# A change to a kernel

A Trainium2 kernel in raw Bass. Each change is traced through the code before it is run; then its result is given, and at the end why.

## The inputs

From the reference program:

~~~python
D_MODEL = 2048
BATCH = 1
SEQ = 128
DEPTH = 1
DEC_BATCH = 1
DEC_SEQ = 128
PAST_LEN = 128
GRID_W = 64
GLA_W = D_MODEL // 2
CONV_W = D_MODEL - GLA_W
GLA_HEADS = 4
DV_HEAD = GLA_W // GLA_HEADS
DK_HEAD = DV_HEAD // 2
GLA_DK = GLA_HEADS * DK_HEAD
GATE_RANK = 16
GATE_TAU = 16.0
CHUNK = 64
CONV_K = 31
N_EXPERTS = 16
N_GROUPS = 4
EXPERTS_PER_GROUP = N_EXPERTS // N_GROUPS
TOP_K = 2
MOE_FF = D_MODEL // 2
EXPERT_BLOCK = 128
DEEPNORM_ALPHA = (2 * DEPTH) ** 0.25
DEEPNORM_BETA = (8 * DEPTH) ** -0.25
EPS = 1e-5
V_START = 2 * GLA_DK
V_END = V_START + GLA_W
SPLIT_POINTS = (GLA_DK, 2 * GLA_DK, V_END, V_END + GLA_W, V_END + GLA_W + GATE_RANK, V_END + GLA_W + 2 * GATE_RANK)
IN_COLS = SPLIT_POINTS[-1] + 2 * CONV_W
kernel_name = 'hybrid_gla_conformer_moe_diffusion_step'
~~~

The reference program's inputs, by name, type and shape:

~~~text
x_prompt: float32 [1, 128, 2048]
x_sample: float32 [1, 128, 2048]
state_gla: float32 [1, 1, 2, 4, 128, 256]
c: float32 [1, 2048]
c_ctx: float32 [2048]
w_mod: float32 [1, 2048, 12288]
b_mod: float32 [1, 12288]
w_in: float32 [1, 2048, 5152]
w_gate_up: float32 [1, 2, 16, 512]
b_gate: float32 [1, 2, 512]
gla_norm_g: float32 [1, 1024]
w_dw: float32 [1, 31, 1024]
b_dw: float32 [1, 1024]
conv_ln_g: float32 [1, 1024]
conv_ln_b: float32 [1, 1024]
w_out: float32 [1, 2048, 2048]
ln1_g: float32 [1, 2048]
ln1_b: float32 [1, 2048]
ln2_g: float32 [1, 2048]
ln2_b: float32 [1, 2048]
w_router: float32 [2048, 16]
b_router: float32 [16]
w_e_gate: float32 [1, 16, 2048, 1024]
w_e_up: float32 [1, 16, 2048, 1024]
w_e_down: float32 [1, 16, 1024, 2048]
~~~

## The kernel

This version passes the check below. Parts that the changes do not touch are left out, as marked.

~~~python
from contextlib import ExitStack
import concourse.bass as bass
from concourse import mybir
ALU = mybir.AluOpType
ACT = mybir.ActivationFunctionType
F32 = mybir.dt.float32
I32 = mybir.dt.int32
U32 = mybir.dt.uint32
AX = mybir.AxisListType
P = 128
G = 2
D = 2048
KT = D // P
BANK = 512
NQ = D // BANK
HEADS, DK, DV = 4, 128, 256
HALF = 64
CAP = 128
ONE, TWO = 32, 64
# ... lines 20 to 22 left out
RANK = 16
NE, NGRP, PER = 16, 4, 4
# ... lines 25 to 30 left out
SLOTS = 8
DEEP = 16
SHARE = (2, 4, 6, 7, 9, 11, 13, 14)
UNIT = 2048
SEG_UNITS = KT
PASS_UNITS = 8
PASSES_IN = 5
PASS_COL = (4128, 3104, 0, 1024, 2048)
Z_COL = 3072
ZPARTS = 3
GATE_BANKS = {1: (1, 2), 0: (2, 3)}
U_BANKS = (5, 6, 0, 5)
BACK_BANKS = ((6, 0), (1, 7))
SUM_BANK = 4
# ... lines 45 to 51 stand in the diff
NPAIR = (NSTEP + 1) // 2
C_ID, C_INCF, C_RESTF, C_INCB, C_RESTB, C_BEFORE, C_ONES, C_IOTA, C_SEL = [P * i for i in range(9)]
C_SUM = C_SEL + 8 * P
C_KEY = C_SUM + 2
C_J = C_KEY + 32
C_EXP = C_J + 16 * MAX_EXTRA
C_OFF = C_EXP + NSTEP + 1
C_END = C_OFF + NSTEP + 1
def hybrid_step(nc, x_prompt, x_sample, state_gla, c, c_ctx, w_mod, b_mod, w_in, w_gate_up, b_gate,
                gla_norm_g, w_dw, b_dw, conv_ln_g, conv_ln_b, w_out, ln1_g, ln1_b, ln2_g, ln2_b,
                w_router, b_router, w_e_gate, w_e_up, w_e_down, table, pos,
                y_prompt, y_sample, new_state):
    with ExitStack() as ctx:
# ... lines 65 to 69 left out
        ps = [ctx.enter_context(nc.psum_tensor(f"bank{i}", [P, BANK], F32)) for i in range(8)]
        ring = sb("ring", [P, SLOTS, UNIT])
        xres = sb("xres", [P, G, D])
        hT = sb("hT", [P, KT, G * P])
        arena = sb("arena", [P, 5 * 2048])
        work = sb("work", [P, 10720])
        const = sb("const", [P, C_END])
# ... lines 77 to 82 left out
        small = sb("small", [P, 64])
        stats = sb("stats", [P, G, NQ, 6])
        rt = sb("rt", [P, 14, 32])
        extra = sb("extra", [P, 4, NE * MAX_EXTRA])
        quarters = sb("quarters", [P, NE])
        steps = sb("steps", [P, 5, NSTEP + 2], I32)
# ... lines 89 to 98 left out
        modrow = part(late, 0, 4, BANK)
# ... lines 100 to 130 left out
        segacc = part(work, 0, G, D)
        segrow = part(work, 3072, BANK)
        seg5acc = part(arena, 0, G, D)
# ... lines 134 to 148 left out
        wsel = part(work, 10240, G, CAP)
        fold = part(work, 10496, TWO)
        wselT = sb("wselT", [P, G, P])
        ident = const[:, C_ID:C_ID + P]
        incl = [const[:, C_INCF:C_INCF + P], const[:, C_INCB:C_INCB + P]]
        rest = [const[:, C_RESTF:C_RESTF + P], const[:, C_RESTB:C_RESTB + P]]
        places = const[:, C_INCF:C_INCF + 4 * P]
        sel = const[:, C_BEFORE:C_BEFORE + G * P].rearrange("p (g s) -> p g s", g=G)
        ln2_rows = const[0:2 * KT, C_IOTA:C_IOTA + P]
        before = const[:, C_BEFORE:C_BEFORE + P]
        ones = const[:, C_ONES:C_ONES + P]
        iota = const[:, C_IOTA:C_IOTA + P]
        g2q = const[:, C_SEL:C_SEL + G * BANK].rearrange("p (g n) -> p g n", g=G)
        key4 = const[:, C_KEY:C_KEY + 32]
        def buffer(sl):
# ... lines 164 to 167 left out
            if sl < SLOTS + 6:
                half = sl - SLOTS - 4
                return hT[:, KT // 2 * half:KT // 2 * (half + 1), :].rearrange("p k t -> p (k t)")
            return late[:, UNIT * (sl - SLOTS - 6):UNIT * (sl - SLOTS - 5)]
        slot = [sem(f"slot{i}") for i in range(DEEP)]
        used = sem("weights_used")
# ... lines 174 to 186 left out
        seg_out, seg_add, seg_dve = [sem(n) for n in ("seg_out", "seg_added", "seg_evacuated")]
        g1_acc, g1_ps, g1_add, col_one = [sem(n) for n in ("g1_products", "g1_sum_ps", "g1_added", "one_columns")]
        g2_sum = sem("g2_sum_ps")
# ... lines 190 to 201 left out
        m_ev, half_out, ln_v, ln_s, xn_rdy, h2_rdy, h2T_ps, h2T_v, h2T_s, lg_ps, lgT_ps, lgT_rdy, quarters_rdy = [sem(n) for n in (
# ... lines 203 to 206 left out
        dch, ach = sem("dve_chain"), sem("act_chain")
        st_sel, st_gath, st_wTp, st_wN, st_xv, st_cmb, st_add, st_gain = [sem(n) for n in (
# ... lines 209 to 211 left out
        places_rdy, g2_row, g2_in, g2q_in, ln2_ps = [sem(n) for n in (
# ... lines 213 to 217 left out
        wmod2, win2, wout2 = w_mod[0], w_in[0], w_out[0]
# ... lines 219 to 222 left out
        def seg_slice(q):
            return slice(32 * q, 32 * q + 32)
        def for_steps(eng, one, two, four):
            eng.wait_ge(tab_rdy, 1)
            with nc.Fori(0, NSTEP, 1, engines=bass.OrderedEngineSet([eng.engine]), head_slot={eng.engine: 0}) as t:
                go = eng.value_load(steps[0:1, 3, bass.ds(t, 1)], min_val=0, max_val=1)
                with eng.If(go > 0):
                    size = eng.value_load(steps[0:1, 1, bass.ds(t, 1)], min_val=1, max_val=3)
# ... lines 231 to 243 left out
        def _(sp):
            n = 0
            by_pe, by_dve = [], []
            def unit(dst, src, dve_unit=False):
                nonlocal n
                if n >= SLOTS:
                    if n - SLOTS in by_dve:
                        sp.wait_ge(g1_acc, G * (by_dve.index(n - SLOTS) + 1))
                    else:
                        sp.wait_ge(used, by_pe.index(n - SLOTS) + 1)
                (by_dve if dve_unit else by_pe).append(n)
                sp.dma_start(dst, src).then_inc(slot[n % SLOTS], 16)
                n += 1
            def segment(s, kts=range(KT)):
                for kt in kts:
                    unit(ring[:, n % SLOTS, :], wmod2[kt * P:(kt + 1) * P, s * D:(s + 1) * D],
                         s == 2 or s == 5 and kt < SEG5_DVE)
# ... lines 261 to 266 left out
            def wide_pass(w, col, us=range(PASS_UNITS), seg=None, kt0=0):
                for i, u in enumerate(us):
                    unit(ring[:, n % SLOTS, :].rearrange("p (i n) -> p i n", i=2),
                         w[u * 256:(u + 1) * 256, col:col + 1024].rearrange("(i p) n -> p i n", i=2))
                    if seg is not None:
                        segment(seg, [kt0 + i])
            for qb in range(NQ):
                first_mod(qb)
                wide_pass(win2, PASS_COL[0], (2 * qb - 1, 2 * qb) if qb else (0,))
            wide_pass(win2, PASS_COL[0], (7,))
            for p in range(1, PASSES_IN):
                wide_pass(win2, PASS_COL[p], seg=(None, 2, 2, 3, None)[p], kt0=8 * ((p - 1) % 2))
# ... lines 279 to 286 stand in the diff
                    if i < 16:
                        stack = w_e_gate if i % 2 == 0 else w_e_up
                        src = stack[0, e, r * 256:(r + 1) * 256, :].rearrange("(p i) n -> p (i n)", i=2)
                    else:
                        src = w_e_down[0, e, (i - 16) * P:(i - 15) * P, :]
                    if i >= 16:
# ... lines 293 to 300 stand in the diff
                        sp.wait_ge(lgT_ps, 2)
                    elif i == SLOTS + 6:
                        sp.wait_ge(g2_row, 32)
                    sp.dma_start(buffer(slot_of(i)), src).then_inc(slot[slot_of(i)], 16)
            for t in range(NE):
                expert(t, t % NGRP * PER + t // NGRP, t == 0)
            sp.wait_ge(tab_rdy, 2)
            with sp.Fori(0, MAX_EXTRA) as j:
                go = sp.value_load(steps[0:1, 3, bass.ds(j + NE, 1)], min_val=0, max_val=1)
                eo = sp.value_load(steps[0:1, 0, bass.ds(j + NE, 1)], min_val=0, max_val=NE - 1)
                with sp.If(go > 0):
                    expert(j + NE, eo)
        @block.gpsimd
        def _(pool):
# ... lines 315 to 317 left out
            def gates(g):
                for d in range(2):
                    pool.wait_ge(gate_out, 4 * (1 - g) + 2 * d + 2)
                    nc.gpsimd.tensor_tensor(gg[:, g, d, :], gg[:, g, d, :], grelu[:, d, :], ALU.add).then_inc(gate_rdy, 1)
            def add_segment(s):
                pool.wait_ge(seg_out, 1)
                nc.gpsimd.tensor_tensor(modrow[:, s - 2, :], modrow[:, s - 2, :], segrow, ALU.add).then_inc(seg_add, 1)
# ... lines 325 to 330 left out
            pool.wait_ge(xn_rdy, 2)
            pool.wait_ge(s_lnb, 32)
            pool.wait_ge(tab_rdy, 2)
            for g in range(G):
                nc.gpsimd.tensor_tensor(xres[:, g, :], xres[:, g, :], lng, ALU.mult).then_inc(pch, 1)
            for g in range(G):
                pool.wait_ge(pch, g + 1)
                nc.gpsimd.tensor_tensor(xres[:, g, :], xres[:, g, :], lnb, ALU.add).then_inc(x1_rdy, 1)
            for g in range(G):
                pool.wait_ge(x1_rdy, g + 1)
                nc.gpsimd.tensor_scalar(xres[:, g, :], xres[:, g, :], ALPHA, None, ALU.mult).then_inc(pch, 1)
        @block.scalar
        def _(act):
            n = 0
            def link(ins):
                nonlocal n
                n += 1
                ins.then_inc(ach, 1)
                act.wait_ge(ach, n)
# ... lines 350 to 352 left out
            act.dma_start(ident, table[:, C_ID:C_ID + P]).then_inc(s_ident, 16)
            act.wait_ge(s_cond, 32)
            nc.scalar.activation(rows[0:32, :], rows[0:32, :], ACT.Silu).then_inc(silu_c, 1)
            act.dma_start(xres[:, 0, :], x_prompt[0]).then_inc(s_x[0], 16)
# ... lines 357 to 360 left out
            act.dma_start(const[:, C_SUM:C_SUM + 2], table[:, C_SUM:C_SUM + 2]).then_inc(s_sum, 16)
            act.dma_start(xres[:, 1, :], x_sample[0]).then_inc(s_x[1], 16)
# ... lines 363 to 370 left out
            act.dma_start(const[:, P:C_SEL], table[:, P:C_SEL]).then_inc(s_const, 16)
            act.dma_start(const[:, C_SUM + 2:C_END], table[:, C_SUM + 2:C_END]).then_inc(s_const, 16)
# ... lines 373 to 376 left out
            for g in range(G):
                act.dma_start(modrow[g:97 + g:32, :, :], mod_rows[:, 2:6, :]).then_inc(s_bmod, 16)
            for i, w in enumerate((ln1_g, ln1_b)):
                for g in range(G):
                    act.dma_start(lnrow[g:97 + g:32, i, :], w[0].rearrange("(q j) -> q j", q=NQ)).then_inc(s_ln, 16)
            for d in range(2):
                for r in range(ZPARTS):
                    at = 32 * r + RANK * d
                    act.dma_start(wgu[at:at + RANK, d, :], w_gate_up[0, d]).then_inc(s_wgu, 16)
            act.dma_start(wgu[32 * ZPARTS:32 * ZPARTS + 1, :, :], b_gate).then_inc(s_wgu, 16)
            def evac(p, dst, func):
                act.wait_ge(used, pass_end(p))
                for g in range(G):
                    for hf in range(2):
                        nc.scalar.activation(dst[:, g, hf * BANK:(hf + 1) * BANK],
                                             ps[pass_bank(p, 2 * g + hf)][:, :], func).then_inc(ev[p], 1)
# ... lines 393 to 399 left out
            nc.scalar.copy(tapT[:, :, :], ps[7][:, 0:256].rearrange("p (c k) -> p c k", c=CC)).then_inc(tap_rdy, 1)
            act.wait_ge(z_ps, 1)
            nc.scalar.copy(zT[0:32 * ZPARTS, :], ps[7][0:32 * ZPARTS, 256:512]).then_inc(z_ev, 1)
# ... lines 403 to 416 left out
            act.wait_ge(used, pass_end(3) + 1)
            nc.scalar.copy(segrow, ps[7][:, :]).then_inc(seg_out, 1)
            for g in range(G):
                act.wait_ge(back_var, g + 1)
                nc.scalar.activation(small[:, 32 + g:33 + g], small[:, 51 + 2 * g:52 + 2 * g], ACT.Sqrt,
                                     bias=small[:, 63:64]).then_inc(back_sd, 1)
            act.wait_ge(gate_rdy, 4)
            evac(4, rs, ACT.Silu)
            def keep(place, signal):
                for g in range(G):
                    act.dma_start(scratch[place, g].rearrange("(q j) -> q j", q=NQ),
                                  modrow[g:97 + g:32, place, :]).then_inc(signal, 16)
# ... lines 429 to 433 left out
            for gi, g in enumerate((1, 0)):
# ... lines 435 to 463 left out
                nc.scalar.activation(small[:, 16 + 4 * g:20 + 4 * g], small[:, 4 * g:4 * g + 4], ACT.Sqrt,
                                     bias=small[:, 63:64], scale=1.0 / DV).then_inc(o_sq, 1)
            act.wait_ge(fin_rdy, 8)
            act.dma_start(new_state[0, 0].rearrange("d h k v -> k d h v"), s0).then_inc(state_out, 16)
            act.wait_ge(o_rdy, 8)
            act.wait_ge(cT_ps, 4)
            act.wait_ge(g1_row, 32)
            broadcast(g1b, 0, g1_in)
            act.wait_ge(row2, 1)
            keep(1, mod2_row)
            keep(2, mod2_row)
            act.wait_ge(state_out, 16)
# ... lines 476 to 496 stand in the diff
                                     bias=small[:, 44 + g:45 + g], accum_out=small[:, 48 + g:49 + g]).then_inc(lexp, 1)
            act.wait_ge(g2_row, 32)
            for g in range(G):
                for q in range(NQ):
                    act.dma_start(g2q[32 * q:32 * q + 32, g, :],
                                  scratch[3, g, q * BANK:(q + 1) * BANK].partition_broadcast(32)).then_inc(g2q_in, 16)
            act.wait_ge(places_rdy, 1)
            act.dma_start(ln2_rows[0:KT, :], r128(ln2_g[0])).then_inc(s_ln2, 16)
            act.dma_start(ln2_rows[KT:2 * KT, :], r128(ln2_b[0])).then_inc(s_ln2, 16)
            act.wait_ge(x1_rdy, 2)
            broadcast(g2b, 3, g2_in)
            def up_done(t):
                act.wait_ge(used, t * STEP_UNITS + (PE_UNITS + 16))
            def down_done(t):
                act.wait_ge(used, t * STEP_UNITS + (PE_UNITS + 24))
            def one(t):
                up_done(t)
                nc.scalar.copy(hs[:, 0, :], ps[0][:, :]).then_inc(bk_a, 1)
                act.wait_ge(bk_hTp, t * 2 + 1)
                nc.scalar.activation(gate32, ps[2][:, 0:256], ACT.Silu).then_inc(bk_a, 1)
            def two(t):
# ... lines 518 to 520 left out
                nc.scalar.copy(yf[:, 0:BANK], ps[1][:, :]).then_inc(bk_y, 2)
            def four(t):
                up_done(t)
                for hf in range(2):
                    nc.scalar.activation(hs[:, hf, :], ps[hf][:, :], ACT.Silu).then_inc(bk_a, 1)
                down_done(t)
                for q in range(2):
                    nc.scalar.copy(yf[:, q * BANK:(q + 1) * BANK], ps[2 + q][:, :]).then_inc(bk_y, 1)
            for_steps(act, one, two, four)
            for g in range(G):
                act.wait_ge(t_var, g + 1)
                nc.scalar.activation(small[:, 40 + g:41 + g], small[:, 37 + 2 * g:38 + 2 * g], ACT.Sqrt,
                                     bias=small[:, 63:64]).then_inc(t_sd, 1)
            y_out = (y_prompt, y_sample)
            for i in range(4):
                g, hf = divmod(i, 2)
                cs = slice(hf * D // 2, (hf + 1) * D // 2)
                act.wait_ge(t_out[g], 2 * hf + 2)
                act.dma_start(y_out[g][0, :, cs], xres[:, g, cs]).then_inc(out_s, 16)
            act.wait_ge(out_s, 64)
        @block.tensor
        def _(pe):
            n = 0
            mm = nc.tensor.matmul
            tr = nc.tensor.transpose
            def arrive():
                pe.wait_ge(slot[n % SLOTS], 16 * (n // SLOTS + 1))
            pe.wait_ge(s_ident, 16)
            pe.wait_ge(silu_c, 1)
            tr(ps[7][:, 0:32], rows[0:32, :], ident[0:32, 0:32]).then_inc(cond_ps, 1)
            def seg_units(bank, kts, first=0, end=KT):
                nonlocal n
                for kt in kts:
                    arrive()
                    for q in range(NQ):
                        last = mm(ps[bank][seg_slice(q), :], condT[:, kt, :],
                                  ring[:, n % SLOTS, q * BANK:(q + 1) * BANK], start=(kt == first), stop=(kt == end - 1))
                    last.then_inc(used, 1)
                    n += 1
# ... lines 560 to 562 left out
            def first_mod(qb):
                nonlocal n
                for s in range(2):
# ... lines 566 to 569 left out
                    for u in range(4):
# ... lines 571 to 574 left out
                        last.then_inc(used, 1)
# ... lines 576 to 602 left out
            def wide_pass(bank, us=range(PASS_UNITS), before=None, after=None):
                nonlocal n
                for u in us:
                    arrive()
                    for i in range(2):
                        kt = 2 * u + i
                        for k in range(4):
                            if before and kt == 0:
                                before(k)
                            g, hf = divmod(k, 2)
                            last = mm(ps[bank[k]][:, :], hT[:, kt, g * P:(g + 1) * P],
                                      ring[:, n % SLOTS, i * 1024 + hf * BANK:i * 1024 + (hf + 1) * BANK],
                                      start=(kt == 0), stop=(kt == KT - 1))
                    last.then_inc(used, 1)
                    n += 1
                    if after:
                        after(u)
# ... lines 620 to 718 left out
            def decays(gi, g):
# ... lines 720 to 731 left out
                for d in range(2):
                    mm(ps[4 + d][:, :], rest[d], gg[:, g, d, :], start=True, stop=True).then_inc(a_ps, 1)
# ... lines 734 to 789 left out
            pe.wait_ge(seg_dve, 1)
# ... lines 791 to 801 left out
            seg_units(0, range(12, 16))
            pe.wait_ge(o_rdy, 8)
            pe.wait_ge(fin_rdy, 8)
            for i in range(G * 8):
                g, kt = divmod(i, 8)
                last = tr(ps[2 + i // 4][:, (i % 4) * P:(i % 4 + 1) * P], vv[:, g, kt * P:(kt + 1) * P], ident)
                if i % 4 == 3:
                    last.then_inc(yT_ps, 1)
            pe.wait_ge(yT_ev, 4)
            wide_pass([0, 1, 2, 3], after=lambda u: skip_unit())
            def h2_transposed(g):
# ... lines 813 to 819 stand in the diff
                    last.then_inc(h2T_ps, 1)
# ... lines 821 to 828 stand in the diff
                last.then_inc(lgT_ps, 1)
            def logits_folded(g):
                pe.wait_ge(quarters_rdy, 1)
# ... lines 832 to 866 stand in the diff
            s_g = [rt[:, 8, 0:NE], rt[:, 8, NE:2 * NE]]
            mm(ps[5][:, 0:NE], before, s_g[0], start=True, stop=True)
            mm(ps[5][:, NE:2 * NE], before, s_g[1], start=True, stop=False)
            mm(ps[5][:, NE:2 * NE], ones, s_g[0], start=False, stop=True)
            mm(ps[5][:, 32:48], ones, s_g[0], start=True, stop=False)
            last = mm(ps[5][:, 32:48], ones, s_g[1], start=False, stop=True)
            last.then_inc(rk_ps, 1)
            def unit_in(t, i):
                sl = slot_of(i)
                pe.wait_ge(slot[sl], t * (32 if sl in SHARE else 16) +
# ... lines 877 to 885 left out
            def up(t, rows, place):
                pe.wait_ge(st_xv, t * 4 + 4)
                for i in range(16):
# ... lines 889 to 898 left out
                    for k in range(2):
                        kt = 8 * k + i // 2
                        for hf in range(2):
                            bank, at, chains = place(i % 2, k, hf)
# ... lines 903 to 905 left out
                    last.then_inc(used, 1)
                pe.wait_ge(st_sel, t + 2)
            def down(t, rows, weights, place):
                pe.wait_ge(bk_hT, t * 2 + 2)
                for i in range(FT):
                    w = unit_in(t, 16 + i)
                    for q in range(NQ):
                        bank, at = place(q)
# ... lines 914 to 916 left out
                    last.then_inc(used, 1)
            def one(t):
# ... lines 919 to 930 left out
                for j in range(G * NQ):
# ... lines 932 to 939 left out
                    mm(ps[j][:, :], wselT[r, g, :], yf[r, g * BANK:(g + 1) * BANK], start=True, stop=True).then_inc(st_cmb, 1)
# ... lines 941 to 956 left out
            def four(t):
                up(t, P, lambda s, k, hf: (2 * s + hf, 0, 1))
                gather_half(0)
                for hf in range(2):
                    pe.wait_ge(bk_v, t * 2 + hf + 1)
# ... lines 962 to 969 left out
                for j in range(G * NQ):
                    g, q = divmod(j, NQ)
                    mm(ps[j][:, :], wselT[:, g, :], yf[:, q * BANK:(q + 1) * BANK], start=True, stop=True).then_inc(st_cmb, 1)
            pe.wait_ge(st_sel, 1)
            gather_half(0)
            gather_half(1)
            pe.wait_ge(seg_dve, 3)
            pe.wait_ge(places_rdy, 1)
# ... lines 978 to 987 left out
        def _(dve):
            n = 0
            v = nc.vector
            def link(ins):
                nonlocal n
                n += 1
                ins.then_inc(dch, 1)
                dve.wait_ge(dch, n)
# ... lines 996 to 1000 left out
            def part_out(qb, s):
                dve.wait_ge(used, (10 * qb - 1 if qb else 0) + 4 * (s + 1))
# ... lines 1003 to 1007 left out
            def x_out(g):
                if g:
                    dve.wait_ge(s_x[1], 32)
                    v.tensor_tensor(xres[:, 1, :], xres[:, 1, :], posb, ALU.add).then_inc(xpos, 1)
# ... lines 1012 to 1021 left out
            v.tensor_scalar(bcol[:, 1], ps[6][:, 72:88].rearrange("p (a c) -> p a c", a=NQ),
                            1.0, None, ALU.add).then_inc(bcol_rdy, 1)
# ... lines 1024 to 1026 left out
            for qb in range(NQ):
# ... lines 1028 to 1030 left out
                v.tensor_tensor(modcol[:, :, qb], ps[6][:, 0:16].rearrange("p (s j c) -> p s j c", s=2, j=NQ),
                                bcol[:, :, qb].unsqueeze(3).broadcast_to([P, 2, NQ, G]), ALU.add).then_inc(col_rdy, 1)
                dve.wait_ge(col_rdy, qb + 1)
                for j in range(NQ):
                    kt = NQ * qb + j
                    v.tensor_scalar(hT[:, kt, 0:P], hT[:, kt, 0:P], modcol[:, 1, qb, j, 0:1], modcol[:, 0, qb, j, 0:1],
                                    ALU.mult, ALU.add).then_inc(h_dve, 1)
            link(v.memset(rt[:, 0:2, :], 0.0))
            link(v.memset(rt[:, 0, 0:1], 1.0))
            v.memset(rt[:, 1, 1:2], 1.0).then_inc(col_one, 1)
# ... lines 1041 to 1049 stand in the diff
                    if kt == 0:
                        last = v.tensor_scalar(acc[:, g, :], w, condT[:, kt, g:g + 1], None, ALU.mult)
                    else:
                        dve.wait_ge(g1_acc, made - 1)
                        last = v.scalar_tensor_tensor(acc[:, g, :], w, condT[:, kt, g:g + 1], acc[:, g, :],
                                                      ALU.mult, ALU.add)
                    last.then_inc(g1_acc, 1)
                    made += 1
            for kt in range(8):
                seg_product(kt)
            dve.wait_ge(used, pass_end(1))
            dve.wait_ge(xpos, 1)
            for i in range(4):
                g, hf = divmod(i, 2)
                dve.wait_ge(ev[0], i + 1)
                cs = slice(hf * BANK, (hf + 1) * BANK)
                v.tensor_tensor(uu[:, g, cs], ps[pass_bank(1, i)][:, :], sig[:, g, cs], ALU.mult).then_inc(ev[1], 1)
# ... lines 1067 to 1076 left out
            for c0 in range(0, CC, 2):
                for k in range(TAPS):
                    for cc in (c0, c0 + 1):
# ... lines 1080 to 1091 left out
                        if done == 180:
                            dve.wait_ge(s_bmod, 32)
                            dve.wait_ge(g1_ps, 1)
                            v.tensor_tensor(modrow[:, 0, :], ps[SUM_BANK][:, :], modrow[:, 0, :], ALU.add).then_inc(g1_add, 1)
            for g in range(G):
# ... lines 1097 to 1099 left out
                v.bn_aggr(small[:, 50 + 2 * g:52 + 2 * g], stats[:, g, 0:2, :]).then_inc(back_var, 1)
# ... lines 1101 to 1107 left out
            def segment_in(s, bank, units):
                dve.wait_ge(used, units)
                v.tensor_tensor(modrow[:, s - 2, :], ps[bank][:, :], modrow[:, s - 2, :], ALU.add).then_inc(seg_dve, 1)
            def gla(gi, g):
                for d in range(2):
# ... lines 1113 to 1117 left out
                    v.scalar_tensor_tensor(qTt[:, d], ps[6][:, :].rearrange("p (h t) -> p h t", h=HEADS), QSCALE,
                                           qTt[:, d], ALU.mult, ALU.mult).then_inc(a_rdy, 1)
                    dve.wait_ge(a_exp, 6 * gi + 3 * d + 2)
                    dve.wait_ge(a_ps, 6 * gi + 6)
                    v.tensor_tensor(kTt[:, d], ps[7][:, :].rearrange("p (h t) -> p h t", h=HEADS), kTt[:, d],
                                    ALU.mult).then_inc(a_rdy, 1)
                    dve.wait_ge(a_exp, 6 * gi + 3 * d + 3)
                    v.tensor_tensor(kdec[:, d, :], qk[:, g, 512:1024], kdec[:, d, :], ALU.mult).then_inc(a_rdy, 2)
# ... lines 1126 to 1133 left out
                if g == 1:
                    dve.wait_ge(s_s0, 16)
                    dve.wait_ge(cT_ps, 4)
                    for i in range(8):
                        d, h = i // 2 % 2, 2 * (i // 4) + i % 2
                        dve.wait_ge(kv_ps, i // 2 + 1)
                        v.scalar_tensor_tensor(smid[:, d, h, :], s0[:, d, h, :], decay[:, d, d, h:h + 1],
                                               ps[4 + 2 * d + h // 2][:, (i % 2) * DV:(i % 2 + 1) * DV],
                                               ALU.mult, ALU.add).then_inc(kv_ev, 1)
                else:
                    dve.wait_ge(kv_ev, 12)
                    for i in range(8):
                        d, h = i // 2 % 2, 2 * (i // 4) + i % 2
                        dve.wait_ge(kv2_ps, i // 2 + 1)
                        v.scalar_tensor_tensor(s0[:, d, h, :], smid[:, d, h, :], decay[:, d, 1 - d, h:h + 1],
                                               ps[4 + 2 * d + h // 2][:, (i % 2) * DV:(i % 2 + 1) * DV],
                                               ALU.mult, ALU.add).then_inc(fin_rdy, 1)
                dve.wait_ge(o_sq, gi + 1)
                link(v.reciprocal(small[:, 20 + 4 * g:24 + 4 * g], small[:, 16 + 4 * g:20 + 4 * g]))
                for h in range(HEADS):
                    v.scalar_tensor_tensor(vv[:, g, h * DV:(h + 1) * DV], ps[2 + h // 2][:, (h % 2) * DV:(h % 2 + 1) * DV],
                                           small[:, 20 + 4 * g + h:21 + 4 * g + h], rs[:, g, h * DV:(h + 1) * DV],
                                           ALU.mult, ALU.mult).then_inc(o_rdy, 1)
# ... lines 1157 to 1159 left out
            segment_in(4, 0, pass_end(4) + 8 + SEG_UNITS)
            for i in range(4):
                g, b = divmod(i, 2)
                dve.wait_ge(yT_ps, i + 1)
                v.tensor_tensor(hT[:, 4 * b:4 * b + 4, g * P:(g + 1) * P],
                                ps[2 + i][:, :].rearrange("p (k t) -> p k t", k=4),
                                gcol[:, 0, 4 * b:4 * b + 4].unsqueeze(2).broadcast_to([P, 4, P]), ALU.mult).then_inc(yT_ev, 1)
            dve.wait_ge(s_ln, 64)
            dve.wait_ge(seg_dve, 2)
            dve.wait_ge(seg_add, 1)
# ... lines 1170 to 1176 stand in the diff
                return row.rearrange("p (m i) -> p i m", i=2)
            def halves(row):
                return row.rearrange("p (i m) -> p i m", i=2)
            def evacuate(p, g):
                nonlocal n
                for hf in range(2):
                    q = 2 * p + hf
                    cs = slice(q * BANK, (q + 1) * BANK)
                    ins = v.tensor_tensor(g1b[:, g, cs], ps[4 * p + 2 * g + hf][:, :], g1b[:, g, cs], ALU.mult)
                    ins.then_inc(m_ev, 1)
                    dve.wait_ge(m_ev, 4 * p + 2 * g + hf + 1)
# ... lines 1188 to 1196 stand in the diff
                else:
                    dve.wait_ge(used, PE_UNITS - (SEG_UNITS - SEG5_DVE))
                evacuate(1, g)
                dve.wait_ge(dch, n)
                v.bn_aggr(small[:, 36 + 2 * g:38 + 2 * g], stats[:, g, :, :]).then_inc(ln_v, 1)
                dve.wait_ge(ln_s, g + 1)
                link(v.reciprocal(small[:, 42 + g:43 + g], small[:, 40 + g:41 + g]))
                if g == 0:
                    dve.wait_ge(mod2_in, 64)
                    dve.wait_ge(g2_sum, 1)
                link(v.scalar_tensor_tensor(halves(h2[:, g, :]), pairs(xres[:, g, :]), small[:, 36 + 2 * g:37 + 2 * g],
# ... lines 1208 to 1232 stand in the diff
            b4 = lambda a: a.unsqueeze(2).broadcast_to([P, a.shape[1], PER])
            bN = lambda a: a.unsqueeze(2).broadcast_to([P, G, NE])
            g16 = lambda i: rt[:, i, 0:32].rearrange("p (g e) -> p g e", g=G)
            dve.wait_ge(s_wr, 48)
            dve.wait_ge(lg_ps, 2)
            link(v.tensor_tensor(g16(0), ps[4][:, G * P:G * P + 2 * NE].rearrange("p (g e) -> p g e", g=G),
                                 br[:, :].unsqueeze(1).broadcast_to([P, G, NE]), ALU.add))
            link(v.tensor_reduce(small[:, 24:26], g16(0), AX.X, ALU.max))
            v.tensor_scalar(small[:, 44:46], small[:, 24:26], -1.0, None, ALU.mult).then_inc(lmax, 1)
            dve.wait_ge(lexp, 2)
# ... lines 1243 to 1254 left out
            grp = rt[:, 7, 0:8]
            best(f8(0).rearrange("p (a b) -> p a b", b=NGRP), small[:, 24:26],
                 rt[:, 3, 0:8].rearrange("p (a b) -> p a b", b=NGRP), grp.rearrange("p (a b) -> p a b", b=NGRP))
            link(v.tensor_tensor(f(4), f(4), f(6), ALU.add))
            v.tensor_tensor(f3(8), f3(4), b4(grp), ALU.mult).then_inc(sel_rdy, 1)
            dve.wait_ge(sel_rdy, 1)
            link(v.tensor_tensor(f(5), f(8), f(2), ALU.mult))
            link(v.tensor_reduce(small[:, 24:26], g16(5), AX.X, ALU.add))
            link(v.reciprocal(small[:, 26:28], small[:, 24:26]))
            link(v.tensor_tensor(g16(5), g16(5), bN(small[:, 26:28]), ALU.mult))
            dve.wait_ge(rk_ps, 1)
            link(v.scalar_tensor_tensor(f(7), ps[5][:, 0:32], 1.0, f(8), ALU.add, ALU.mult))
            link(v.tensor_scalar(f(7), f(7), -1.0, None, ALU.add))
            ex = lambda i: extra[:, i, :].rearrange("p (j e) -> p j e", j=MAX_EXTRA)
            exs = lambda i: extra[:, i, 0:MAX_EXTRA]
            jn = lambda a: a.unsqueeze(1).broadcast_to([P, MAX_EXTRA, NE])
# ... lines 1271 to 1276 stand in the diff
                    link(v.tensor_copy(rt[:, b, 0:sh], rt[:, a, 0:sh]))
                    link(v.tensor_tensor(rt[:, b, sh:width], rt[:, a, sh:width], rt[:, a, 0:width - sh], ALU.add))
                    a, b, sh = b, a, 2 * sh
                return a
            by_step = lambda a: a.rearrange("p (g e) -> p e g", g=NGRP)
            over = rt[:, 10, 0:NE].rearrange("p (e g) -> p e g", g=NGRP)
            link(v.tensor_scalar(over, by_step(cnt), ONE + 0.5, None, ALU.is_gt))
            link(v.scalar_tensor_tensor(over, by_step(cnt), TWO + 0.5, over, ALU.is_gt, ALU.add))
            link(v.tensor_scalar(steps[:, 1, 0:NE], rt[:, 10, 0:NE], 1.0, None, ALU.add))
            v.tensor_scalar(steps[:, 2, 0:NE], rt[:, 10, 0:NE], float(P), None, ALU.mult).then_inc(tab_rdy, 1)
            def extra_steps():
# ... lines 1288 to 1293 left out
                v.tensor_scalar(steps[:, 3, NE:NSTEP], exs(1), NE - 0.5, None, ALU.is_lt).then_inc(tab_rdy, 1)
            def select(t, e, place):
# ... lines 1296 to 1300 left out
                last.then_inc(st_sel, 1)
            def select_next(t):
                e = dve.value_load(steps[0:1, 0, bass.ds(t, 1)], min_val=0, max_val=NE - 1)
                first = dve.value_load(steps[0:1, 2, bass.ds(t, 1)], min_val=0, max_val=3 * P)
                select(t, e, places[:, bass.ds(first, P)])
# ... lines 1306 to 1316 left out
            def add(t):
                for j in range(8):
# ... lines 1319 to 1321 left out
                    v.tensor_tensor(xres[:, g, cs], ps[j][:, :], xres[:, g, cs], ALU.add).then_inc(st_add, 1)
            def gain_add(t):
                dve.wait_ge(pch, 2 * G)
                dve.wait_ge(g2_in, 16 * G)
                for j in range(9):
                    if j < 8:
                        g, q = divmod(j, 4)
                        dve.wait_ge(st_cmb, t * 8 + (j + 1))
                        v.tensor_tensor(ps[j][:, :], ps[j][:, :], g2b[:, g, q * BANK:(q + 1) * BANK],
                                        ALU.mult).then_inc(st_gain, 1)
                    if j:
# ... lines 1333 to 1335 left out
                        v.tensor_tensor(xres[:, g, cs], ps[j - 1][:, :], xres[:, g, cs], ALU.add).then_inc(st_add, 1)
            def one(t):
                weights_next(t)
                dve.wait_ge(used, t * STEP_UNITS + (PE_UNITS + 16))
# ... lines 1340 to 1343 left out
                v.tensor_tensor(hTs, gate32.rearrange("p (c s) -> p c s", c=4),
                                ps[3][:, 0:256].rearrange("p (c s) -> p c s", c=4), ALU.mult).then_inc(bk_hT, 2)
                gathered_next(t, 1)
                dve.wait_ge(g2q_in, 16 * G * NQ)
                v.memset(small[:, 62:63], 0.0).then_inc(st_gain, 8)
                dve.wait_ge(used, t * STEP_UNITS + (PE_UNITS + 24))
                for g in range(G):
                    v.tensor_tensor(yf[:, g * BANK:(g + 1) * BANK], ps[3][:, :], g2q[:, g, :], ALU.mult).then_inc(bk_y, 2)
                dve.wait_ge(pch, 2 * G)
                add(t)
            def two(t):
                weights_next(t)
                dve.wait_ge(bk_a, t * 2 + 2)
                v.tensor_tensor(ups, hs[:, 0, :], ps[1][:, :], ALU.mult).then_inc(bk_v, 2)
# ... lines 1358 to 1361 left out
                dve.wait_ge(used, t * STEP_UNITS + (PE_UNITS + 24))
                v.tensor_copy(yf[:, BANK:2 * BANK], ps[3][:, :]).then_inc(bk_y, 2)
                gain_add(t)
            def four(t):
                weights_next(t)
                for hf in range(2):
                    dve.wait_ge(bk_a, t * 2 + hf + 1)
                    v.tensor_tensor(hs[:, hf, :], hs[:, hf, :], ps[2 + hf][:, :], ALU.mult).then_inc(bk_v, 1)
                gathered_next(t, 0)
                for hf in range(2):
                    dve.wait_ge(bk_hTp, t * 2 + hf + 1)
                    v.tensor_copy(hT8[:, 4 * hf:4 * hf + 4, :],
                                  ps[hf][:, :].rearrange("p (c s) -> p c s", c=4)).then_inc(bk_hT, 1)
                gathered_next(t, 1)
                dve.wait_ge(used, t * STEP_UNITS + (PE_UNITS + 24))
# ... lines 1377 to 1385 stand in the diff
            extra_steps()
            for_steps(dve, one, two, four)
            v.memset(small[:, 62:63], 0.0).then_inc(added, 1)
            dve.wait_ge(added, 1)
            for g in range(G):
                for q in range(NQ):
                    link(v.bn_stats(stats[:, g, q, :], xres[:, g, q * BANK:(q + 1) * BANK]))
                v.bn_aggr(small[:, 36 + 2 * g:38 + 2 * g], stats[:, g, :, :]).then_inc(t_var, 1)
            for g in range(G):
                dve.wait_ge(t_sd, g + 1)
                link(v.reciprocal(small[:, 42 + g:43 + g], small[:, 40 + g:41 + g]))
                for q in range(NQ):
# ... lines 1398 to 1402 left out
                    v.scalar_tensor_tensor(xres[:, g, cs], xres[:, g, cs], small[:, 42 + g:43 + g], ps[4 + q][:, :],
                                           ALU.mult, ALU.add).then_inc(t_out[g], 1)
# ... lines 1405 to 1455 left out
~~~

## The check

Each version is built for the chip and then run in the instruction-level simulator with its race detector on. The run must end, and the outputs must be finite and agree with the reference within bounds. A version can fail by a data race, a semaphore race, a deadlock, NaN or inf, wrong values, a read of memory that it has not written, or a refusal by the build. The simulator fills memory that was never written with NaN and refuses most reads of bytes that still belong to an earlier tile.

## Change 1, to the kernel above

~~~diff
--- before.py
+++ after.py
@@ -45,7 +45,7 @@
 H2T_BANKS = (0, 1, 2, 5)
 STEP_UNITS = 24
 PRE_UNITS = 6 * SEG_UNITS + (PASSES_IN + 2) * PASS_UNITS
-SEG5_DVE = 8
+SEG5_DVE = SEG_UNITS
 PE_UNITS = PRE_UNITS - SEG_UNITS - SEG5_DVE
 MAX_EXTRA = G * P * 2 // (CAP + 1)
 NSTEP = NE + MAX_EXTRA
@@ -279,8 +279,9 @@
             segment(3, range(8, KT))
             segment(4)
             wide_pass(wout2, 0, seg=5)
-            wide_pass(wout2, 1024)
-            segment(5, range(SEG5_DVE, KT))
+            for half in range(2):
+                wide_pass(wout2, 1024, range(4 * half, 4 * half + 4))
+                segment(5, range(8 + 4 * half, 12 + 4 * half))
             def expert(t, e, first=False):
                 for i in range(STEP_UNITS):
                     r = i // 2
@@ -293,8 +294,10 @@
                         sp.wait_ge(used, t * STEP_UNITS + (PE_UNITS + SHARE[i - 16] + 1))
                     elif not first:
                         sp.wait_ge(used, t * STEP_UNITS + (PE_UNITS + last_in(i) - STEP_UNITS + 1))
+                    elif i < 4:
+                        sp.wait_ge(used, PE_UNITS - 4 + i + 1)
                     elif i < SLOTS:
-                        sp.wait_ge(used, PE_UNITS + i - SLOTS + 1)
+                        sp.wait_ge(g1_acc, G * (2 * SEG_UNITS - 8 + i + 1))
                     elif i == SLOTS:
                         sp.wait_ge(h2_rdy, 2)
                     elif i == SLOTS + 4:
@@ -476,21 +479,30 @@
             act.wait_ge(mod2_row, 64)
             broadcast(G2b, 2, mod2_in)
             broadcast(B2b, 1, mod2_in)
-            for g in range(G):
+            def deviation(g):
                 act.wait_ge(ln_v, g + 1)
                 nc.scalar.activation(small[:, 40 + g:41 + g], small[:, 37 + 2 * g:38 + 2 * g], ACT.Sqrt,
                                      bias=small[:, 63:64]).then_inc(ln_s, 1)
-                for b in range(2):
-                    act.wait_ge(h2T_ps, 4 * g + 2 * b + 2)
-                    nc.scalar.copy(hT[:, 4 * (2 * b + 1):4 * (2 * b + 2), g * P:(g + 1) * P],
-                                   ps[H2T_BANKS[2 * b + 1]][:, :].rearrange("p (k t) -> p k t", k=4)).then_inc(h2T_s, 1)
+            def columns(g, b):
+                act.wait_ge(h2T_ps, 4 * g + b + 1)
+                nc.scalar.copy(hT[:, 4 * b:4 * b + 4, g * P:(g + 1) * P],
+                               ps[H2T_BANKS[b]][:, :].rearrange("p (k t) -> p k t", k=4)).then_inc(h2T_s, 1)
+            def logits_out(g):
                 act.wait_ge(lgT_ps, g + 1)
                 nc.scalar.copy(lgT[:, g, :], ps[4][:, g * P:(g + 1) * P]).then_inc(lgT_rdy, 1)
+            deviation(0)
+            act.wait_ge(seg_dve, 3)
+            keep(3, g2_row)
+            for b in range(4):
+                columns(0, b)
+            deviation(1)
+            logits_out(0)
+            columns(1, 1)
+            columns(1, 3)
+            logits_out(1)
             act.wait_ge(h2_rdy, 2)
             act.dma_start(lng, ln1_g[0].partition_broadcast(P)).then_inc(s_lnb, 16)
             act.dma_start(lnb, ln1_b[0].partition_broadcast(P)).then_inc(s_lnb, 16)
-            act.wait_ge(seg_dve, 3)
-            keep(3, g2_row)
             act.wait_ge(lmax, 1)
             for g in range(G):
                 nc.scalar.activation(rt[:, 1, g * NE:(g + 1) * NE], rt[:, 0, g * NE:(g + 1) * NE], ACT.Exp,
@@ -813,7 +825,7 @@
                 pe.wait_ge(h2_rdy, g + 1)
                 for b in range(4):
                     if g:
-                        pe.wait_ge((h2T_v, h2T_s)[b % 2], b // 2 + 1)
+                        pe.wait_ge(h2T_s, b + 1)
                     for i in range(4):
                         kt = 4 * b + i
                         last = tr(ps[H2T_BANKS[b]][:, i * P:(i + 1) * P], h2[:, g, kt * P:(kt + 1) * P], ident)
@@ -821,8 +833,9 @@
             def logits(g):
                 if g == 0:
                     pe.wait_ge(s_wr, 48)
-                pe.wait_ge(h2T_v, 2 * (g + 1))
-                pe.wait_ge(h2T_s, 2 * (g + 1))
+                else:
+                    pe.wait_ge(h2T_v, 2)
+                pe.wait_ge(h2T_s, 4 + 2 * g)
                 for kt in range(KT):
                     last = mm(ps[4][seg_slice(kt % NQ), g * P:(g + 1) * P], wr_pairs[:, kt * NE:(kt + 2) * NE],
                               hT[:, kt, g * P:(g + 1) * P], start=(kt < NQ), stop=(kt >= KT - NQ))
@@ -832,35 +845,32 @@
                 pe.wait_ge(lgT_rdy, g + 1)
                 mm(ps[4][:, G * P + g * NE:G * P + (g + 1) * NE], lgT[:, g, :], quarters[:, :],
                    start=True, stop=True).then_inc(lg_ps, 1)
-            for g in range(G):
-                for u in range(PASS_UNITS):
-                    at = (n + u) % SLOTS
-                    pe.wait_ge(slot[at], 16 * ((n + u) // SLOTS + 1))
-                    for i in range(2):
-                        kt = 2 * u + i
-                        for hf in range(2):
-                            last = mm(ps[4 + 2 * g + hf][:, :], hT[:, kt, g * P:(g + 1) * P],
-                                      ring[:, at, i * 1024 + hf * BANK:i * 1024 + (hf + 1) * BANK],
-                                      start=(kt == 0), stop=(kt == KT - 1))
-                    if g == 0 and u == PASS_UNITS - 1:
-                        last.then_inc(half_out, 1)
-                    if g == 1:
-                        last.then_inc(used, 1)
-                    if g == 0 and u == 5:
-                        pe.wait_ge(m_ev, 4)
-                        pe.wait_ge(g1_acc, G * (SEG_UNITS + SEG5_DVE))
-                        for h in range(G):
-                            for q in range(NQ):
-                                last = mm(ps[3][seg_slice(q), :], rt[:, h, :], seg5acc[:, h, q * BANK:(q + 1) * BANK],
-                                          start=(h == 0), stop=False)
-                        last.then_inc(g2_sum, 1)
-                    if g == 1 and u == 4:
-                        h2_transposed(0)
-            n += PASS_UNITS
+            for g, u in [(g, 4 * half + i) for half in range(2) for g in range(G) for i in range(4)]:
+                unit = n + u + 4 * (u // 4)
+                at = unit % SLOTS
+                pe.wait_ge(slot[at], 16 * (unit // SLOTS + 1))
+                for i in range(2):
+                    kt = 2 * u + i
+                    for hf in range(2):
+                        last = mm(ps[4 + 2 * g + hf][:, :], hT[:, kt, g * P:(g + 1) * P],
+                                  ring[:, at, i * 1024 + hf * BANK:i * 1024 + (hf + 1) * BANK],
+                                  start=(kt == 0), stop=(kt == KT - 1))
+                if g == 0 and u == PASS_UNITS - 1:
+                    last.then_inc(half_out, 1)
+                if g == 1:
+                    last.then_inc(used, 1)
+                if g == 1 and u == 5:
+                    pe.wait_ge(m_ev, 4)
+                    pe.wait_ge(g1_acc, G * (SEG_UNITS + SEG5_DVE))
+                    for h in range(G):
+                        for q in range(NQ):
+                            last = mm(ps[3][seg_slice(q), :], rt[:, h, :], seg5acc[:, h, q * BANK:(q + 1) * BANK],
+                                      start=(h == 0), stop=(h == 1))
+                    last.then_inc(g2_sum, 1)
+            h2_transposed(0)
             logits(0)
-            seg_units(3, range(SEG5_DVE, KT))
+            h2_transposed(1)
             logits_folded(0)
-            h2_transposed(1)
             logits(1)
             logits_folded(1)
             pe.wait_ge(sel_rdy, 1)
@@ -1041,9 +1051,9 @@
             dve.wait_ge(s_ident, 16)
             v.tensor_reduce(quarters[:, :], ident.rearrange("p (q r) -> p r q", q=NQ)[:, NE:2 * NE, :], AX.X, ALU.add).then_inc(quarters_rdy, 1)
             made = 0
-            def seg_product(kt, first=2 * SEG_UNITS + PASS_UNITS, acc=segacc):
+            def seg_product(kt, first=2 * SEG_UNITS + PASS_UNITS, acc=segacc, stride=2):
                 nonlocal made
-                unit = first + 2 * kt + 1
+                unit = first + stride * kt + 1
                 dve.wait_ge(slot[unit % SLOTS], 16 * (unit // SLOTS + 1))
                 w = ring[:, unit % SLOTS, :]
                 for g in range(G):
@@ -1170,7 +1180,7 @@
             link(v.scalar_tensor_tensor(lnrow[:, 1, :], modrow[:, 2, :], 1.0, lnrow[:, 1, :], ALU.add, ALU.mult))
             link(v.scalar_tensor_tensor(modrow[:, 2, :], modrow[:, 2, :], 1.0, lnrow[:, 0, :], ALU.add, ALU.mult))
             v.tensor_tensor(modrow[:, 1, :], modrow[:, 1, :], lnrow[:, 1, :], ALU.add).then_inc(row2, 1)
-            for kt in range(SEG5_DVE):
+            for kt in range(8):
                 seg_product(kt, PRE_UNITS - (SEG_UNITS - SEG5_DVE) - 2 * PASS_UNITS - SEG5_DVE, seg5acc)
             dve.wait_ge(g1_in, 32)
             def pairs(row):
@@ -1188,9 +1198,25 @@
                     link(v.scalar_tensor_tensor(xres[:, g, cs], xres[:, g, cs], ALPHA, g1b[:, g, cs], ALU.mult, ALU.add))
                     v.bn_stats(stats[:, g, q, :], xres[:, g, cs]).then_inc(dch, 1)
                     n += 1
+            def tables():
+                link(v.tensor_tensor(fold, ident[:, 0:TWO], ident[:, TWO:P], ALU.add))
+                for i, size in enumerate((ONE, TWO, P)):
+                    link(v.tensor_copy(places[:, i * P:(i + 1) * P].rearrange("p (a b) -> p a b", b=size),
+                                       iota[:, 0:size].unsqueeze(1).broadcast_to([P, P // size, size])))
+                v.tensor_scalar(places[:, 3 * P:4 * P], iota, float(CAP), None, ALU.add).then_inc(places_rdy, 1)
+                link(v.memset(steps[:, 1, :], 3))
+                link(v.memset(steps[:, 2, :], 3 * P))
+                link(v.memset(steps[:, 3, 0:NE], 1))
+                link(v.memset(steps[:, 3, NE:], 0))
+                link(v.memset(steps[:, 0, :], 0))
+                link(v.tensor_copy(steps[:, 0, 0:NSTEP + 1], const[:, C_EXP:C_EXP + NSTEP + 1]))
             dve.wait_ge(used, PE_UNITS - (SEG_UNITS - SEG5_DVE) - PASS_UNITS)
             evacuate(0, 0)
             evacuate(0, 1)
+            for kt in range(8, 12):
+                seg_product(kt, PRE_UNITS - 12 - 9, seg5acc, 1)
+            for kt in range(12, 16):
+                seg_product(kt, PRE_UNITS - 4 - 13, seg5acc, 1)
             for g in range(G):
                 if g == 0:
                     dve.wait_ge(half_out, 1)
@@ -1208,25 +1234,14 @@
                                             pairs(G2b[:, g, :]), ALU.subtract, ALU.mult))
                 v.scalar_tensor_tensor(halves(h2[:, g, :]), halves(h2[:, g, :]), small[:, 42 + g:43 + g],
                                        pairs(B2b[:, g, :]), ALU.mult, ALU.add).then_inc(h2_rdy, 1)
-                for b in range(2):
-                    dve.wait_ge(h2T_ps, 4 * g + 2 * b + 1)
-                    v.tensor_copy(hT[:, 8 * b:8 * b + 4, g * P:(g + 1) * P],
-                                  ps[H2T_BANKS[2 * b]][:, :].rearrange("p (k t) -> p k t", k=4)).then_inc(h2T_v, 1)
-            segment_in(5, 3, PE_UNITS)
-            for g in range(G):
-                v.tensor_scalar(xres[:, g, :], xres[:, g, :], small[:, 36 + 2 * g:37 + 2 * g],
-                                small[:, 42 + g:43 + g], ALU.subtract, ALU.mult).then_inc(xn_rdy, 1)
-            link(v.tensor_tensor(fold, ident[:, 0:TWO], ident[:, TWO:P], ALU.add))
-            for i, size in enumerate((ONE, TWO, P)):
-                link(v.tensor_copy(places[:, i * P:(i + 1) * P].rearrange("p (a b) -> p a b", b=size),
-                                   iota[:, 0:size].unsqueeze(1).broadcast_to([P, P // size, size])))
-            v.tensor_scalar(places[:, 3 * P:4 * P], iota, float(CAP), None, ALU.add).then_inc(places_rdy, 1)
-            link(v.memset(steps[:, 1, :], 3))
-            link(v.memset(steps[:, 2, :], 3 * P))
-            link(v.memset(steps[:, 3, 0:NE], 1))
-            link(v.memset(steps[:, 3, NE:], 0))
-            link(v.memset(steps[:, 0, :], 0))
-            link(v.tensor_copy(steps[:, 0, 0:NSTEP + 1], const[:, C_EXP:C_EXP + NSTEP + 1]))
+                if g == 0:
+                    dve.wait_ge(g2_sum, 1)
+                    v.tensor_tensor(modrow[:, 3, :], ps[3][:, :], modrow[:, 3, :], ALU.add).then_inc(seg_dve, 1)
+                    tables()
+            for b in range(2):
+                dve.wait_ge(h2T_ps, 4 + 2 * b + 1)
+                v.tensor_copy(hT[:, 8 * b:8 * b + 4, P:2 * P],
+                              ps[H2T_BANKS[2 * b]][:, :].rearrange("p (k t) -> p k t", k=4)).then_inc(h2T_v, 1)
             f = lambda i: rt[:, i, 0:32]
             f3 = lambda i: rt[:, i, 0:32].rearrange("p (a b) -> p a b", b=PER)
             f8 = lambda i: rt[:, 13, 8 * i:8 * i + 8]
@@ -1271,6 +1286,10 @@
             jrow = const[:, C_J:C_J + NE * MAX_EXTRA].rearrange("p (j e) -> p j e", j=MAX_EXTRA)
             cnt, ov = rt[:, 9, 0:NE], rt[:, 9, NE:2 * NE]
             link(v.tensor_copy(cnt, ps[5][:, 32:48]))
+            dve.wait_ge(places_rdy, 1)
+            for g in range(G):
+                last = v.tensor_scalar(sel[:, g, :], places[:, 2 * P:3 * P], rt[:, 7, g * NE:g * NE + 1], None, ALU.is_equal)
+            last.then_inc(st_sel, 1)
             def prefix(a, b, width):
                 sh = 1
                 while sh < width:
@@ -1377,9 +1396,14 @@
                 for q in range(2, 4):
                     v.tensor_copy(yf[:, q * BANK:(q + 1) * BANK], ps[2 + q][:, :]).then_inc(bk_y, 1)
                 gain_add(t)
-            dve.wait_ge(places_rdy, 1)
             dve.wait_ge(tab_rdy, 1)
-            select_next(0)
+            size_at = dve.value_load(steps[0:1, 2, 0:1], min_val=0, max_val=3 * P)
+            for g in range(G):
+                link(v.tensor_scalar(wsel[:, g, :], places[:, bass.ds(size_at, P)], rt[:, 7, g * NE:g * NE + 1],
+                                     rt[:, 5, g * NE:g * NE + 1], ALU.is_equal, ALU.mult))
+            for g in range(G):
+                v.tensor_scalar(xres[:, g, :], xres[:, g, :], small[:, 36 + 2 * g:37 + 2 * g],
+                                small[:, 42 + g:43 + g], ALU.subtract, ALU.mult).then_inc(xn_rdy, 1)
             gathered(lambda n: n, 0)
             gathered(lambda n: n, 1)
             v.memset(small[:, 62:63], 0.0).then_inc(st_add, 8)
~~~

### Trace

1. Hunks in order.
- `SEG5_DVE` 8→16. `PRE_UNITS` = 96+56 = 152; `PE_UNITS` 128→120.
- sp: the last w_out pass is split into halves, each followed by four seg-5 units.
- sp `expert`: the first expert's waits for slots 0–7 (`used`, `g1_acc`).
- ACT: `deviation`, `columns`, `logits_out`; `keep(3, g2_row)` moves up; `h2T_s` now counts 4+2.
- PE `h2_transposed`/`logits`: new `h2T_s`/`h2T_v` thresholds.
- PE pass loop: halves interleaved over g, bank 3 sum at g=1,u=5, `seg_units(3, ...)` gone.
- DVE: `stride`, `tables()` moved, products for kt 8–15, modrow row 3 add, fewer hT copies.
- DVE: `sel` built before the prefix sums; `wsel` and `xn_rdy` later.

2. Unit numbering. Before w_out there are 32+40+48 = 120 units. The first w_out pass alternates W,S over 120..135. Then W 136..139, S 140..143 (kt 8–11), W 144..147, S 148..151 (kt 12–15).
DVE base: 152−0−16−16 = 120, unit 120+2kt+1, so 121..135. Next, `PRE_UNITS - 12 - 9` = 131, stride 1: kt=8 gives 140, kt=11 gives 143. `PRE_UNITS - 4 - 13` = 135: kt=12 gives 148, kt=15 gives 151.
PE: n = 136, `unit = n + u + 4 * (u // 4)`: u=0→136, u=3→139, u=4→144, u=7→147. All three engines agree. The dropped `n += PASS_UNITS` has no later printed reader on PE.

3. Does sp free slots correctly? `by_pe` holds 112 entries before unit 136, and PE's `used` after the first w_out pass is 112. Unit 144 waits for unit 136, `used` ≥ 113, raised at g=1,u=0 after g=0 has read the same slot. Unit 148 waits for 140, DVE index 16+8 = 24, `g1_acc` ≥ 50, which is the second product of kt=8. Unit 141 waits for 133 (kt=6), made before the evacuations. Counts match.

4. First expert. i=0..3 wait `used` ≥ 117..120, raised by units 144..147. i=4: G·(32−8+5) = 58 = 2·29, kt=12's products. i=7: 64, kt=15. Slots 4–7 are last read by DVE only, so these are the right semaphores.

5. Can PE and DVE block each other? At g=1,u=5 PE waits `m_ev` ≥ 4 and `g1_acc` ≥ 64. DVE reaches these through evacuate(0,*) (`used` ≥ 120−0−8 = 112) and products to kt 15, whose units 148..151 follow 144..147, which need only `used` 113..116 from half 0. DVE needs `half_out` only afterwards, and PE has raised it at g=0,u=7 before u=5 of g=1. No cycle.

6. Accumulation. Banks 4,5 (g=0) and 6,7 (g=1) are now open together, but each group owns a whole bank, start at kt=0 and stop at kt=15. The Trainium skill has one start clear one bank over the written quadrants, so the others keep their bits. Are 6,7 free that early? `pe.wait_ge(fin_rdy, 8)` and `o_rdy` precede the pass, and banks 4,5 already started there.
Bank 3: each quadrant q gets h=0 start, h=1 stop; four quadrants of 32 rows fill 128. `m_ev` ≥ 4 shows bank 3's evacuation complete.

7. DVE, g=0: `used`-free wait on `half_out`, evacuate banks 4,5, `ln_v` 1, `ln_s` 1 from `deviation(0)`, `g2_sum`, h2, `h2_rdy` 1. Then `v.tensor_tensor(modrow[:, 3, :], ps[3][:, :], ...)` after `g2_sum`, `seg_dve` → 3 (the earlier wait for 2 precedes it on this queue). ACT waits `seg_dve` 3 before `keep(3)`, so the DMA reads finished bytes; sp's `g2_row` wait still guards reuse of `late`.

8. The h2 phase, for a cycle: ACT columns(0,0..3) wait `h2T_ps` 1..4, and PE needs only `h2_rdy` 1. `deviation(1)` needs `ln_v` 2, which DVE raises after `used` ≥ 120 (all PE units). `logits_out(0)` waits `lgT_ps` 1; PE's logits(0) needs `h2T_s` ≥ 4, already given. h2_transposed(1) needs `h2_rdy` 2, raised after `ln_s` 2. logits_folded(0) needs `lgT_rdy` 1. Every wait is fed by something earlier.

9. Counts in g=1: transposes reuse bank b after `h2T_s` ≥ b+1, ACT's in-order copies. DVE copies at `h2T_ps` 5 and 7 (banks 0, 2; hT 0–3, 8–11); ACT at 6 and 8 (banks 1, 5; hT 4–7, 12–15). All 16 k-tiles are covered. logits(1) waits `h2T_v` 2, `h2T_s` 6. Total 4+2 fits.

10. Bank collisions. Bank 4: ACT reads it in `logits_out(0)` while PE runs h2_transposed(1) on 0,1,2,5; PE touches bank 4 again only after `lgT_rdy` 1. Bank 5 at h2_transposed(0): evacuate(1,0) waited on its `m_ev` before h2. DVE's bank 3 read meets PE on 6,7,0,1,2,5,4 only, its 6,7 evacuation on 0,1,2,5,4 only. Disjoint.

11. `tables()` earlier. `places` covers `incl`/`rest`, last read in the decays and in `gla`, long joined by DVE waits. `iota` is read before `places_rdy`, and ACT overwrites it only after `places_rdy`. `steps` is its own tensor. `fold` sits at work 10496..10560; which tensors share that tail is in the left-out lines. It is not under h2, since the earlier order also wrote it while h2 was needed by the gather. G2b, B2b and g1b placement is not shown.

12. Early `sel`. It overlays `before` and `ones`; PE's last reads are the rank matmuls, and `rk_ps` ≥ 1 is waited. Key `rt[:, 7, g*NE]` is expert 0, matching t=0 in sp's `expert` order, and is final by a linked op. It uses `places[:, 2P:3P]`, a plain 0..127, rather than the table of the chosen size. For sizes 32 and 64 the two agree on the first `rows` columns; the repeated copies are lost. Does `up` use only the first `rows`? It is given `rows`, but the operand lines are left out. `wsel`, whose copies the quadrant reads `wselT[r, g, :]` need, still uses the sized table.

13. `st_sel` reaches 1 before `wsel` is written. Could PE transpose stale `wsel`? `up` opens with `pe.wait_ge(st_xv, t * 4 + 4)`, and the `gathered` calls come after both linked `wsel` writes on DVE, so reads inside the step are ordered. The printed PE lines before the steps only gather. That suspicion falls, subject to lines 978–987.

14. PE gathers now overlap DVE's prefix work; DVE reads no PSUM there, and `cnt`'s copy from bank 5 is linked before `sel`. `size_at` loads steps row 2 after `tab_rdy` 1; 3P+P = 4P stays in `places`. The two-op tensor_scalar with two fp32 pointers is legal.

15. small 36..39 and 42..43 are not rewritten between (the router uses 24–27, 44–45, 48–49, 54–55). Pool waits `xn_rdy` 2 and `tab_rdy` 2, and DVE issues both before anything that waits on `pch`.

16. Weighing: no printed line yields a fault. The riskiest new access is PE's `wsel` read after the early `st_sel`, closed by `up`'s `st_xv` wait; next are the unreplicated `sel` (wrong values if `up` used the copies) and `fold`'s placement. The forecast is a pass.

Verdict before the run: it passes the check (chance of passing: 80 in 100).

### Result

The version passed the check. It also gave the right result on a Trainium2 chip.

## Why change 1 passed

A near version failed with a data race:

~~~text
PsumBankConflict: PSUM bank conflict (core 0): PE WRITE(bank5) and the earlier DVE READ(bank5) both use PSUM bank 5, partitions 0-31, and nothing orders them: the earlier instruction is DVE instruction #517 and engine PE is only synchronized with DVE instructions through #516.
Prior Instruction I-4851 : DVE TensorCopy out=[dt.float32@rt_set+288:[[448, 128], [1, 16]]] in=[dt.float32@bank5_set+32:[[512, 128], [1, 16]]]  update:S[dve_chain]++1
[cut]
~~~

From that version to this one:

~~~diff
--- before.py
+++ after.py
@@ -1281,8 +1281,4 @@
             link(v.scalar_tensor_tensor(f(7), ps[5][:, 0:32], 1.0, f(8), ALU.add, ALU.mult))
             link(v.tensor_scalar(f(7), f(7), -1.0, None, ALU.add))
-            dve.wait_ge(places_rdy, 1)
-            for g in range(G):
-                last = v.tensor_scalar(sel[:, g, :], places[:, 2 * P:3 * P], rt[:, 7, g * NE:g * NE + 1], None, ALU.is_equal)
-            last.then_inc(st_sel, 1)
             ex = lambda i: extra[:, i, :].rearrange("p (j e) -> p j e", j=MAX_EXTRA)
             exs = lambda i: extra[:, i, 0:MAX_EXTRA]
@@ -1291,4 +1287,8 @@
             cnt, ov = rt[:, 9, 0:NE], rt[:, 9, NE:2 * NE]
             link(v.tensor_copy(cnt, ps[5][:, 32:48]))
+            dve.wait_ge(places_rdy, 1)
+            for g in range(G):
+                last = v.tensor_scalar(sel[:, g, :], places[:, 2 * P:3 * P], rt[:, 7, g * NE:g * NE + 1], None, ALU.is_equal)
+            last.then_inc(st_sel, 1)
             def prefix(a, b, width):
                 sh = 1
~~~

The place most easily broken is the early `st_sel`. Raising it before the arithmetic that fills `steps` lets PE pass `pe.wait_ge(st_sel, 1)` and issue `gather_half(0)` and `gather_half(1)` while DVE is still working. DVE's last printed read of bank 5 in the router is `link(v.tensor_copy(cnt, ps[5][:, 32:48]))`. Here that copy stands before the `sel` operations, and `link` waits for its completion through `dch`, so the `st_sel` increment follows the read.

The near version differs only by putting the `sel` block, with `last.then_inc(st_sel, 1)`, ahead of that copy. Its message names DVE #517 as a TensorCopy from `bank5_set+32` to `rt_set+288`, updating `dve_chain`. That is `cnt`: column 32 of bank 5, and row 9 of `rt` at 9·32 = 288. PE is synchronized only through #516, likely the second `sel` operation that carries `st_sel`. The PE write is likely a gather matmul; the part of the message shown does not name it.

The kernel before the change raised `st_sel` in `select_next(0)`, after that copy. The rule comes from the message: same bank and partitions, two engines, nothing ordering them. The Trainium skill's PSUM page says a TensorE write meeting a VectorE read in one bank and quadrant raises a hardware error. The near version on a chip: not run.

The trace in hindsight. The forecast was right. Step 14 decided it: it states that the `cnt` copy from bank 5 is linked before `sel`, the very order that the near version lacks. Step 12 had already waited `rk_ps` for the overlay of `before` and `ones`.

One detail of step 14 does not hold in the printed code: the work that the PE gathers newly overlap is not the prefix sums. `prefix` is only defined after the `sel` block, and no call to it is printed before `extra_steps()`, which DVE runs after both `gathered` calls in either version. The new overlap is with the operations on `over` and `steps`, then `wsel` and the `xn_rdy` operations, whose printed operands are all in SBUF, so the step's conclusion stands.

Step 12 (whether `up` uses only the first `rows` columns), step 13 (PE's reads of `wsel`, subject to left-out lines) and step 11 (what `fold` shares in `work`) rested on unprinted lines. The bodies of `gathered` and `extra_steps()` are left out too. The simulator result settles these for the inputs run; the chip run gave the right result.

To carry over. When a semaphore that releases another engine is raised earlier, list every PSUM read that the raising engine still has ahead in the banks the released engine will write, and check that the increment follows the completion of each one that no other wait orders against those writes.
